# A change to a kernel

A Trainium2 kernel in raw Bass. Each change is traced through the code before it is run; then its result is given, and at the end why.

## The inputs

From the reference program:

~~~python
D_MODEL = 1024
BATCH = 1
SEQ = 256
DEPTH = 1
GRID_W = 64
CTX_LEN = 256
CHUNK = 64
GLA_HEADS = 4
GLA_DK = 64
GLA_DV = 128
GLA_GATE_RANK = 16
GLA_GATE_TAU = 16.0
RET_HEADS = 4
RET_DK = 128
RET_DV = 128
RET_GAMMA_EXP0 = 5
ROPE_BASE = 10000.0
N_EXPERTS = 16
EC_CAPACITY_FACTOR = 2
EXPERT_FF = 1408
N_ADA = 6
EPS = 1e-6
GLA_QK = GLA_HEADS * GLA_DK
GLA_V = GLA_HEADS * GLA_DV
RET_QK = RET_HEADS * RET_DK
RET_V = RET_HEADS * RET_DV
MIX_WIDTH = GLA_V + RET_V
IN_WIDTHS = (GLA_QK, GLA_QK, GLA_V, 2 * GLA_GATE_RANK, GLA_V, RET_QK, RET_QK, RET_V, RET_V)
IN_WIDTH = sum(IN_WIDTHS)
IN_SPLIT_POINTS = tuple(int(p) for p in np.cumsum(IN_WIDTHS)[:-1])
F32 = jnp.float32
DEPTH_2 = 2
D_MIX = D_MODEL
N_MIXERS = 4
GROUP_W = D_MIX // N_MIXERS
N_PARTS = 10
D_IN = N_PARTS * GROUP_W
CONV_A_K = 31
DIFF_HEADS = 4
DIFF_DQK = GROUP_W // (2 * DIFF_HEADS)
DIFF_DV = 2 * DIFF_DQK
ROPE_HALF = DIFF_DQK // 2
Q_BLOCK = 128
CHUNK_2 = 128
SG_GROUPS = 4
CONV_D_K = 3
def setup_inputs(seed=0):
    out = dict(first_inputs(seed))
    for name, value in second_inputs(seed + 1).items():
        if name != "x":
            out[name + "_2"] = value
    return out
def setup_inputs(seed=0):
    import zlib
    import numpy as np
    out = dict(_drawn_inputs(seed))
    spreads = {}
    factors = {'norm1_w': 4.676,
     'gla_gate_b': 5.121,
     'gla_norm_w': 8.0,
     'ret_norm_w': 7.799,
     'norm2_w': 5.976,
     'conv_a_b_2': 8.0,
     'ln_a_g_2': 7.263,
     'ln_a_b_2': 64.0,
     'lam_q1_2': 4.025,
     'lam_k1_2': 5.82,
     'lam_q2_2': 8.0,
     'lam_k2_2': 8.0,
     'subln_g_2': 7.027,
     'sg_ln_g_2': 7.622,
     'sg_ln_b_2': 64.0,
     'sg_b_2': 7.55,
     'norm2_g_2': 3.54}
    for name, (base, spread) in spreads.items():
        noise = np.random.default_rng([zlib.crc32(name.encode()), seed]).standard_normal(out[name].shape)
        drawn = base * np.exp(spread * noise) if base else spread * noise
        out[name] = jnp.asarray(drawn.astype(out[name].dtype))
    for name, factor in factors.items():
        out[name] = (out[name] * factor).astype(out[name].dtype)
    return out
~~~

## The kernel

This version passes the check below. Parts that the changes do not touch are left out, as marked.

~~~python
from contextlib import ExitStack
import numpy as np
import concourse.bass as bass
from concourse import mybir
F32 = mybir.dt.float32
F32R = mybir.dt.float32r
ACT = mybir.ActivationFunctionType
ALU = mybir.AluOpType
AX = mybir.AxisListType
P = 128
T = 256
N2 = 2 * T
D = 1024
KT = D // P
EPS = 1e-6
# ... lines 16 to 25 left out
DQ = 32
# ... lines 27 to 93 left out
def build(nc, ap, out):
    with ExitStack() as ctx:
        TOTAL = 53003
        big = ctx.enter_context(nc.sbuf_tensor("big", [P, TOTAL], F32))
        PB = [ctx.enter_context(nc.psum_tensor(f"bank{i}", [P, 512], F32))[:, :] for i in range(8)]
        BIG_AT = nc.sbuf_base - 4 * TOTAL
        sems = {}
        def S(name):
            if name not in sems:
                sems[name] = ctx.enter_context(nc.semaphore(name))
            return sems[name]
# ... lines 105 to 125 left out
        resid = pers_view("resid", KT, N2)
        h = pers_view("h", KT, N2)
        wr = pers_view("wr", KT, E)
        csil_all = pers_view("csil", 2 * KT * 32 + 10)
# ... lines 130 to 135 left out
        rs = pers_view("rs", N2)
        rm = pers_view("rm", 16)
        w_sq, eps_t = rm[:, 0:8], rm[:, 8:9]
# ... lines 139 to 145 left out
        def v0(name, *dims):
            return view(PERS + names2["v0"][0] + V0_AT[name][0], *dims)
# ... lines 148 to 153 left out
        ident, ones, sel2 = c0("ident", P), c0("ones", P), c0("sel2", 4, 2)
# ... lines 155 to 319 left out
        NWB, WU = 4, KT * P
# ... lines 321 to 361 left out
        def unit1(t, u):
            return t[u % NWB].rearrange("p (k n) -> p k n", k=4)
        def w_unit(n):
# ... lines 365 to 367 left out
            return slot(MLP_SLOT[2 + c], 4, D)[:, :, q * 256:(q + 1) * 256]
        def w_split(t, n, k=KT):
            return t[n % NWB].rearrange("p (k n) -> p k n", k=k)
# ... lines 371 to 394 left out
            def link(ins):
                n[0] += 1
                ins.then_inc(S(name), 1)
                eng.wait_ge(S(name), n[0])
            return link
        def bc(a, axis, shape):
            return a.unsqueeze(axis).to_broadcast(shape)
        def proj1_pairs():
# ... lines 403 to 405 left out
            def tm(dst, p):
                return [(P, 512, 2 * x, 0, "D", dst[:, 2 * x:2 * x + 2, p * 256:(p + 1) * 256], None)
# ... lines 408 to 440 left out
        def proj2_tiles(layer):
# ... lines 442 to 444 left out
            out = [[fm(256, m, "A", tg[:, m, 0:nf], "sigmoid") for m in range(2)]
                   + [fm(0, m, "D", glu[:, m, 0:nf // T, 15:15 + T], ("times", tg[:, m, 0:nf], m)) for m in range(2)],
                   [fm(0, m, "A", tc[:, m, 0:nf], None) for m in range(2)]
                   + [fm(256, m, "D", cx[:, m, 0:nf // T, 1:1 + T], ("times", tc[:, m, 0:nf], m)) for m in range(2)],
                   [fm(0, m, "A", qf[:, m, 0:nf], None) for m in range(2)]
                   + [fm(256, m, "A", kf[:, m, 0:nk], None, nk) for m in range(2)],
                   [(P, nk, True, 0, None, "A", vt[:, m * nk // T:(m + 1) * nk // T, :], None) for m in range(2)]
                   + [fm(256, m, "A", uf[:, m, 0:nf], "gelu") for m in range(2)],
                   [(P, nf, True, 0, None, "A", sv[:, m * nf // T:(m + 1) * nf // T, :], "gelu") for m in range(2)]
# ... lines 454 to 464 stand in the diff
            PROJ2_AT.append(at)
            at += sum(len(g) for g in proj2_tiles(l_))
            OUT2_AT.append(at)
# ... lines 468 to 478 left out
        def n_d(groups):
            return sum(t[5] == "D" for g in groups for t in g)
# ... lines 481 to 511 left out
        def _(sp):
# ... lines 513 to 521 left out
            sp.dma_start(big[:, PERS + names2["v0"][0]:PERS + names2["v0"][0] + V0_N], ap["v0"]).then_inc(S("first_in"), 16)
            sp.dma_start(resid[:, :, 0:T], ap["xT"]).then_inc(S("tokens_in"), 16)
            sp.dma_start(resid[:, :, T:N2], ap["ctxT"]).then_inc(S("tokens_in"), 16)
# ... lines 525 to 590 left out
            def ada2_load(n):
                b = ADA2_BUF[n]
                if n == 5:
                    sp.wait_ge(S("ss"), SS_AT[3] + 1)
# ... lines 595 to 599 left out
            for layer in range(2):
# ... lines 601 to 620 left out
                if layer:
                    sp.wait_ge(S("ss"), SS_AT[5] + 1)
# ... lines 623 to 638 left out
            for q in range(4):
                sp.wait_ge(S("final"), 2 * q + 2)
                sp.dma_start(out[:, 2 * q:2 * q + 2, :], resid[:, 2 * q:2 * q + 2, 0:T]).then_inc(S("stored"), 16)
            sp.wait_ge(S("stored"), 64)
        @block.gpsimd
        def _(pool):
# ... lines 645 to 658 left out
            pool.dma_start(resid[:, :, T:N2], ap["ctx2T"]).then_inc(S("second_in"), 16)
# ... lines 660 to 673 left out
            for v in range(28 + 64):
# ... lines 675 to 678 left out
                elif v < 28:
# ... lines 680 to 685 left out
        def _(pe):
# ... lines 687 to 691 left out
            def mm(o, l, r, start=True, stop=True):
                return nc.tensor.matmul(o, l, r, start=start, stop=stop)
# ... lines 694 to 730 left out
            def ada_step(*chunks):
                ada_columns()
                for i in chunks:
# ... lines 734 to 743 stand in the diff
                    for tt in range(2):
                        for x, t in enumerate(order):
                            m = mm(PB[SS_BANK[k]][:, 2 * tt:2 * tt + 2], sq[:, t, tt * P:(tt + 1) * P], ones[:, 0:2], x == 0, x == 1)
                    m.then_inc(S("ss"), 1)
                    return
                for x, t in enumerate(order):
                    if k == 0:
# ... lines 751 to 760 stand in the diff
                        pe.wait_ge(S("sq_a"), SQ_AT[k] + KT)
                    m = mm(PB[SS_BANK[k]][:, 0:n], ones, sq[:, t, 0:n], x == 0, x == len(order) - 1)
                m.then_inc(S("ss"), 1)
            def spread_rstd(k):
                pe.wait_ge(S("rstd"), COMPACT[k])
# ... lines 766 to 771 stand in the diff
            def bank_free(n):
                if n >= 4:
                    s, v = tiles.emptied(n - 4)
                    pe.wait_ge(s, v)
# ... lines 776 to 788 left out
            norm_sums(0, N2)
# ... lines 790 to 818 left out
            for p, pair in enumerate(proj1_pairs()):
                pe.wait_ge(S("w_lo_ready"), 2 * p + 2 + LEAD)
                for x, (_, N, tt, col, owner, _, _) in enumerate(pair):
# ... lines 822 to 825 left out
                    if tt == "turned":
                        pe.wait_ge(*tiles.emptied(len(proj1_pairs()[0])))
                        for y in range(2):
                            m = nc.tensor.transpose(PB[t % 4][:, y * P:(y + 1) * P], gktm[:, y, col * P:(col + 1) * P], ident)
# ... lines 830 to 854 left out
                if p == 1:
                    q = tiles.add("D")
# ... lines 857 to 1026 left out
                tiles.add("D")
# ... lines 1028 to 1032 left out
                bank_free(tiles.add("D"))
# ... lines 1034 to 1042 left out
            pe.wait_ge(S("tile_out_D"), tiles.owner.count("D"))
# ... lines 1044 to 1102 left out
            def expert_step(i, q):
# ... lines 1104 to 1137 left out
                if q == 5:
                    pe.wait_ge(S("gs_out"), i + 1)
                    mm(PB[4], ident[0:E, i:i + 1].to_broadcast([E, P]), pa).then_inc(S("bc_ps"), 1)
# ... lines 1141 to 1145 left out
            def c_norm_sum():
                for k in range(KT):
                    m = mm(PB[3][:, 0:T], ones, c_mix[:, k, :], k == 0, k == KT - 1)
                m.then_inc(S("ss"), 1)
# ... lines 1150 to 1285 left out
            pe.wait_ge(S("selg_ready"), E)
            scatter(E - 1, 0)
            scatter(E - 1, 1)
            keep_busy(10, 7)
# ... lines 1290 to 1296 stand in the diff
                    keep_busy(4, 5)
                def layer_norm_sums(r):
                    if r == 0:
# ... lines 1300 to 1358 left out
                    if n % 12 and n % 4 == 0:
                        ada_cols(n // 4 - 1)
                    ada_rows(n)
# ... lines 1362 to 1367 stand in the diff
                        pe.wait_ge(S("tile_out_A"), A_TILES_BEFORE[layer] + n_a(proj2_tiles(layer)[:3]))
                        mm(PB[4], c2("rot2", P), qf[:, :, 0:T]).then_inc(S("rope2_ps"), 1)
                        mm(PB[5], c2("rot2", P), kf[:, :, 0:T]).then_inc(S("rope2_ps"), 1)
                    for x, (_, n, tok_major, _, _, owner, _, _) in enumerate(group):
# ... lines 1372 to 1376 left out
                        elif j > 1:
                            unit_product(j, n, tok_major, owner)
                ada_step(ADA2_GAP[layer][0])
                for x in ("A", "D"):
# ... lines 1381 to 1432 left out
                ts = units_begin(20, 4, "D")
# ... lines 1434 to 1450 left out
                for q in range(4, KT):
                    unit_product(20 + q, nf, False, "D")
                pe.wait_ge(*tiles.emptied(OUT2_AT[layer] + 5))
                def context_sums():
# ... lines 1455 to 1457 left out
                    m.then_inc(S("ss"), 1)
                b = dve_split(layer, 28)
                hb = KT + 24 * layer + 2 * KT
                def mlp_pe(i, paired):
# ... lines 1462 to 1482 left out
                    if layer == 0 and paired:
                        pe.wait_ge(S("rms"), 7)
# ... lines 1485 to 1504 left out
        def _(act):
# ... lines 1506 to 1508 left out
            def ada_out(*chunks):
                for i in chunks:
# ... lines 1511 to 1516 left out
                    A(part[:, b % 3, :], PB[ada_bank(i)], ACT.Copy).then_inc(S("ada_part"), 1)
            def norm_sqrt(k, n):
                A(rm[:, 9:10], eps_t, ACT.Sqrt)
                act.wait_ge(S("ss"), SS_AT[k] + 1)
# ... lines 1521 to 1524 left out
                A(rs[:, 0:n], sums, ACT.Sqrt, bias=eps_t, scale=1.0 / D).then_inc(S("rms"), 1)
            def norm_shift(k):
                a = NORMS[k][0]
                layer, _, row = NORM_SETS[a]
                for t in range(KT):
                    act.wait_ge(S("hn"), t + 1)
                    A(h[:, t, 0:T], h[:, t, 0:T], ACT.Identity, bias=modv[:, layer, row - 8 + t, 0:1]).then_inc(S("h_a"), 1)
# ... lines 1532 to 1536 left out
            A(lg[:, 1, :], v0("rdl", 8), ACT.Abs).then_inc(S("exp_log"), 1)
# ... lines 1538 to 1547 left out
            for t in range(4):
                A(h[:, t, :], resid[:, t, :], ACT.Square).then_inc(S("sq_a"), 1)
# ... lines 1550 to 1552 left out
            def w1_high(u):
                if u % 4 == 0:
                    act.wait_ge(S(f"slot_full{u // 4 % 2}"), 16 * (u // 4 % 2 + u // 8 + 1))
                if u >= NWB:
                    act.wait_ge(S("tile_in"), PAIR_END[(u - NWB) // 2])
                A(unit1(w1_hi, u), unit1_raw(u), ACT.Copy).then_inc(S("w_hi_ready"), 1)
# ... lines 1559 to 1576 left out
            for p, pair in enumerate(proj1_pairs()):
                if p == 2:
                    n += 1
                if p == 4:
                    for tt in range(4):
                        act.wait_ge(S("gate_ps"), tt + 1)
                        A(la[:, tt, :], PB[(6, 4)[tt % 2]], ACT.Copy).then_inc(S("gate_out"), 1)
# ... lines 1584 to 1603 left out
                if p == 0:
                    act.wait_ge(S("gate_in"), 32)
                    A(wgz_hi, wgz, ACT.Copy).then_inc(S("wgz_split"), 1)
# ... lines 1607 to 1613 left out
                if p == 6:
                    A(lt, lt, ACT.Ln, bias=1.0).then_inc(S("exp_log"), 1)
                    A(lg[:, 1, :], lg[:, 1, :], ACT.Ln, bias=1.0).then_inc(S("exp_log"), 1)
            act.wait_ge(S("tile_in"), PROJ1_END[-1])
            for n in range(4):
                act.wait_ge(S("decay_ps"), n + 1)
                dst = kw[:, n, :] if n < 2 else ke[:, n - 2, :]
                A(dst, PB[4 + n], ACT.Exp, scale=1 / GATE_TAU).then_inc(S("decay_out"), 1)
            act.wait_ge(S("la_lg_wk"), 2)
            def decays(hh):
                if hh >= 2:
                    act.wait_ge(S("dec_ready"), hh - 1)
                for d in range(2):
                    i_ = A(dec_t[:, hh % 2, d * 512:(d + 1) * 512], c1("rel", 2, 512)[:, d, :], ACT.Exp,
                           scale=lg[:, 0, d * 4 + hh:d * 4 + hh + 1])
# ... lines 1629 to 1638 left out
            A(em, em, ACT.Exp, scale=-1 / GATE_TAU).then_inc(S("decay_out"), 1)
# ... lines 1640 to 1646 left out
            for hp2 in range(2):
                act.wait_ge(S("mixer_ps"), hp2 + 4)
                A(og[:, hp2:GH:2, :], PB[4 + hp2][:, :].rearrange("p (a b) -> p a b", a=2), ACT.Copy).then_inc(S("j_out"), 1)
            for hh in range(RH):
                for d in range(2):
                    i_ = A(rqd[:, hh, d * T:(d + 1) * T], c1("qpos", 2, T)[:, d, :], ACT.Exp,
                           scale=lg[:, 0, d * 4 + hh:d * 4 + hh + 1])
# ... lines 1654 to 1660 left out
            A(rs[:, 0:8], rs[:, 0:8], ACT.Sqrt).then_inc(S("hn_rms"), 1)
            ada_out(20)
            for hh in range(RH):
                act.wait_ge(S("or_ps"), hh + 1)
                A(orr[:, hh, :], PB[6 + hh % 2][:, 0:T], ACT.Copy).then_inc(S("or_out"), 1)
            act.wait_ge(S("hn_step"), 5)
            A(rs[:, 8:16], rs[:, 8:16], ACT.Sqrt).then_inc(S("hn_rms"), 1)
            ada_out(21)
            for mt in range(KT):
                act.wait_ge(S("tile_out_D"), n_d(proj1_tiles()) + 1 + mt + 1)
                A(h[:, mt, 0:T], resid[:, mt, 0:T], ACT.Square).then_inc(S("sq_a"), 1)
# ... lines 1672 to 1676 left out
            for n in range(4):
# ... lines 1678 to 1680 left out
                A(htm_full[:, n % 2, n // 2, :], src, ACT.Copy).then_inc(S("htm_out"), 1)
# ... lines 1682 to 1686 left out
            def gathered(k):
                act.wait_ge(S("xeT_ps"), KT + k + 1)
                A(xeT[:, k, NEAR:E * CAP], PB[k % 4][:, NEAR:E * CAP], ACT.Copy).then_inc(S("xeT_out"), 1)
            C_FUNC = {"gate": ACT.Sigmoid, "u": ACT.Gelu_apprx_tanh, "sv": ACT.Gelu_apprx_tanh}
            C_INTO = {"gate": c_tg, "q": c_q, "k": kf[:, :, T:N2], "cg": c_tc, "u": c_u, "bg": c_bg}
            def expert_step(i, q):
# ... lines 1693 to 1697 left out
                if q == 5:
# ... lines 1699 to 1701 left out
                    A(bcs, PB[4], ACT.Copy).then_inc(S("bcs_out"), 1)
# ... lines 1703 to 1705 left out
                if q == 11:
# ... lines 1707 to 1709 left out
                    A(ye, PB[6][:, 0:256], ACT.Copy).then_inc(S("ye_out"), 1)
            def c_evict(n):
                _, kind, m_ = C_TILES[n]
                act.wait_ge(*c_tile_ready(n))
                bank, func = PB[C_BANK[n]], C_FUNC.get(kind, ACT.Copy)
# ... lines 1715 to 1720 left out
            def c_exps(u):
                act.wait_ge(S("amax"), u + 1)
                for comp in range(2):
                    c_ = 2 * (u % 2) + comp
                    i_ = A(c_E[:, u % 2, comp, :], PB[comp][:, 0:T], ACT.Exp, bias=c_s4[:, 16 + c_:17 + c_],
                           scale=float(DQ) ** -0.5, accum_out=c_s4[:, 20 + c_:21 + c_])
                i_.then_inc(S("exp_done"), 1)
            def c_weights_out(u):
# ... lines 1729 to 1731 left out
                A(c_WT, PB[2][:, 0:T], ACT.Copy).then_inc(S("wt_ready"), 1)
            def ctx_step(step):
                for x, base in enumerate((C_SQ1, C_SQ2)):
                    if step == base:
# ... lines 1736 to 1739 left out
                        A(c_mix[:, 0:4, :], c_x[:, 0:4, :], ACT.Square).then_inc(S("c_sq"), 1)
                    if step == base + 2:
                        act.wait_ge(S("ss"), x + 3)
                        A(c_rs[:, 0, :], PB[3][:, 0:T], ACT.Sqrt, bias=eps_t, scale=1.0 / D).then_inc(S("rms"), 1)
                    if step in (base + 3, base + 4):
                        for t in range(4 * (step - base - 3), 4 * (step - base - 2)):
                            act.wait_ge(S("c_hs"), KT * x + t + 1)
                            A(c_h[:, t, :], c_h[:, t, :], ACT.Identity,
                              bias=modv[:, 1, 24 * x + t, 1:2]).then_inc(S("c_h"), 1)
# ... lines 1749 to 1761 left out
                if step == C_LN - 2:
                    act.wait_ge(S("sv_var"), 1)
                    A(c_s4[:, 12:14], c_s4[:, 12:14], ACT.Sqrt).then_inc(S("sv_std"), 1)
                if step == C_LN + 1:
                    act.wait_ge(S("ln_var"), 1)
                    A(c_rs, c_rs, ACT.Sqrt).then_inc(S("ln_std"), 1)
                if step == C_LN + 2:
                    act.wait_ge(S("ln_out"), 1)
                    for m_ in range(2):
                        i_ = A(c_mix[:, m_, :], c_tg[:, m_, :], ACT.Silu, bias=v2(0, "lab", 2)[:, m_:m_ + 1],
                               scale=v2(0, "lag", 2)[:, m_:m_ + 1])
# ... lines 1773 to 1780 left out
                        A(c_h1[:, r % 2, u_, :], PB[n % 2][:, 0:T], ACT.Relu).then_inc(S("c_relu"), 1)
            for i in range(E):
                for q in range(12):
# ... lines 1784 to 1796 stand in the diff
                    s = j // 4 % 3 if j < 28 else MLP_SEM[0]
                    loads = mlp_loads[layer][s] - (7 - s + 2) // 3 + j // 12 if j < 28 else mlp_loads[layer][s]
                    act.wait_ge(S(f"slot_full{s}"), 16 * (loads + 1))
                if j >= NWB:
                    act.wait_ge(S("tile_in"), PROJ2_AT[layer] + unit_tiles(j - NWB))
                A(proj_split(w_hi, j), proj_unit(layer, j) if j < 28 else w_unit(j - 28), ACT.Copy) \
                    .then_inc(S("w_hi_ready"), 1)
            for layer in range(2):
                nf = T
                k0 = 3 + 2 * layer
                def ada2_out(n):
                    if n % 4 < 3:
                        return
                    act.wait_ge(S("ada2_used"), n + 1)
                    if n > 3:
                        act.wait_ge(S("ada2_cols"), n // 4)
                    A(part2[:, 0:256], PB[7][:, 0:256], ACT.Copy).then_inc(S("ada2_part"), 1)
                def h_high(tiles_):
                    for k in tiles_:
                        A(h_hi[k][:, 0:nf], h[:, k, 0:nf], ACT.Copy).then_inc(S("h_hi_ready"), 1)
# ... lines 1817 to 1831 stand in the diff
                        j = n - PROJ2_AT[layer]
                        if owner == "A":
                            act.wait_ge(S("tile_in"), n + 1)
# ... lines 1835 to 1837 left out
                            scale = float(DQ) ** -0.5 if j in (8, 9) else 1.0
                            total = s4[:, 8 + j - 16:9 + j - 16] if j in (16, 17) else None
                            A(dst, src, FUNC[func], scale=scale, accum_out=total).then_inc(S("tile_out_A"), 1)
                        if j < 18:
                            w_high(layer, j + NWB)
                        n += 1
                        if j == 17:
                            act.wait_ge(S("tile_out_A"), A_TILES_BEFORE[layer] + n_a(proj2_tiles(layer)) - 2)
                            link(A(s4[:, 10:12], s4[:, 8:10], ACT.Copy, scale=-1.0 / GW))
                            for m_ in range(2):
                                i_ = A(sv_dev[:, m_, :], sv[:, m_, :], ACT.Square, bias=s4[:, 10 + m_:11 + m_],
                                       accum_out=s4[:, 12 + m_:13 + m_])
                            link(i_)
                            A(s4[:, 12:14], s4[:, 12:14], ACT.Sqrt, bias=eps_t, scale=1.0 / GW).then_inc(S("sv_std"), 1)
                A(rm[:, 9:10], eps_t, ACT.Exp)
                w_high(layer, 18 + NWB)
                units = attn_units(layer)
                u0 = UNIT_AT[layer]
                def exps(u):
# ... lines 1857 to 1859 left out
                    for comp in range(2):
                        i_ = A(Eb[:, u % 2, comp, :], PB[2 * (u % 2) + comp], ACT.Exp,
                               bias=s4[:, 16 + 2 * (u % 2) + comp:17 + 2 * (u % 2) + comp],
# ... lines 1863 to 1866 left out
                for g in ADA2_GAP[layer]:
                    ada2_out(g)
                for u, (s_, qt, hh) in enumerate(units):
                    if u + 1 < len(units):
                        exps(u + 1)
                    if u == 0:
                        w_high(layer, 19 + NWB)
                    ada2_out(ADA2_UNIT[layer] + u)
                    if u == 7:
                        act.wait_ge(S("ln_var"), layer + 2)
                        A(rs[:, 0:nf], rs[:, 0:nf], ACT.Sqrt).then_inc(S("ln_std"), 1)
# ... lines 1878 to 1880 left out
                    A(weights_to(u), PB[4][:, :].rearrange("p (a b) -> p a b", a=2), ACT.Copy).then_inc(S("wt_ready"), 1)
# ... lines 1882 to 1885 left out
                A(tc, PB[6][:, :].rearrange("p (a b) -> p a b", a=2), ACT.Square).then_inc(S("osq_ready"), 1)
                for g in ADA2_TAIL[layer]:
                    ada2_out(g)
# ... lines 1889 to 1891 left out
                A(rs, PB[4], ACT.Sqrt, bias=eps_t, scale=1.0 / 64).then_inc(S("o_rms"), 1)
                act.wait_ge(S("ln_out"), layer + 2)
                for m_ in range(2):
                    i_ = A(mix[:, m_, 0:nf], acca[:, m_, 0:nf], ACT.Silu,
                           bias=v2(layer, "lab", 2)[:, m_:m_ + 1], scale=v2(layer, "lag", 2)[:, m_:m_ + 1])
# ... lines 1897 to 1901 left out
                for q in range(KT):
                    w_high(layer, 20 + q + NWB)
                    act.wait_ge(S("tile_out_D"), D_TILES_AFTER_OUT[layer] - KT + q + 1)
                    a_, row = NORM_SETS[3 + 2 * layer][0], NORM_SETS[3 + 2 * layer][2]
                    if q == 0:
                        A(r_hi[:, :, T:T + 2], modv[:, a_, row - 8:row, 0:1].to_broadcast([P, KT, 2]), ACT.Copy)
                    A(sq_out[:, q, 0:nf], resid[:, q, 0:nf], ACT.Square).then_inc(S("sq_a"), 1)
                    A(r_hi[:, q, 0:nf], resid[:, q, 0:nf], ACT.Copy, scale=asc[:, 3 + 2 * layer, q, 0:1]) \
                        .then_inc(S("h_hi_ready"), 1)
                    if layer == 0:
                        A(h[:, q, T:N2], resid[:, q, T:N2], ACT.Square).then_inc(S("cx_sq"), 1)
                norm_sqrt(k0 + 1, nf)
                if layer == 0:
                    act.wait_ge(S("ss"), 7)
                    A(rs[:, T:N2], PB[5][:, 0:T], ACT.Sqrt, bias=eps_t, scale=1.0 / D).then_inc(S("rms"), 1)
                def h1_high(i, n):
                    c, q = n // 4, n % 4
                    act.wait_ge(S("h1_sq"), 32 * layer + 8 * i + n + 1)
                    A(h1_hi[c][:, q, 0:nf], h1[:, c, q, 0:nf], ACT.Copy).then_inc(S("h1_hi_ready"), 1)
                def mlp_round(i, last, context=False):
                    for n in range(16):
# ... lines 1923 to 1926 left out
                        if n < 12 or not last:
# ... lines 1928 to 1931 left out
                            A(round_split(w_hi, m), w_unit(m), ACT.Copy).then_inc(S("w_hi_ready"), 1)
# ... lines 1933 to 1938 left out
                        if context and (i, n) in CONTEXT_AT:
                            k = CONTEXT_AT.index((i, n))
                            act.wait_ge(S("cx_scaled"), KT + k + 1)
                            A(h_hi[k][:, T:N2], h[:, k, T:N2], ACT.Identity, bias=modv[:, 2, k, 1:2]).then_inc(S("cx_hi"), 1)
                        if n >= 12 and last:
                            nx = T
                            for dt in (2 * q, 2 * q + 1):
                                act.wait_ge(S("y_out"), 64 * layer + 56 + dt + 1 + 4)
                                A(h[:, dt, 0:nx], resid[:, dt, 0:nx], ACT.Square).then_inc(S("sq_a"), 1)
# ... lines 1948 to 1959 left out
        def _(dve):
# ... lines 1961 to 1964 left out
            def tt(o, a, b, op):
                return V.tensor_tensor(o, a, b, op)
            def norm_apply(k, n, first=0, last_=KT):
                rstd = rstd_ps if k in COMPACT else rs
                a, w, _ = NORMS[k]
                if a is None:
                    for t in range(KT):
                        V.scalar_tensor_tensor(resid[:, t, 0:n], resid[:, t, 0:n],
                                               v0("norms", 8, KT)[:, w, t:t + 1], rstd[:, 0:n], ALU.mult, ALU.mult) \
                            .then_inc(S("final"), 1)
                    return None
                layer, _, row = NORM_SETS[a]
                if k not in SPLIT_NORM:
                    for t in range(KT):
                        i_ = V.scalar_tensor_tensor(h[:, t, 0:T], resid[:, t, 0:T], asc[:, a, t, 0:1], rstd[:, 0:T],
                                                    ALU.mult, ALU.mult)
                        i_.then_inc(S("hn"), 1)
                    return i_
                hh = h_hi if k else hh1
                for t in range(first, last_ + 1):
                    if t < last_:
                        for s_ in range(n // T):
                            c_ = slice(s_ * T, (s_ + 1) * T)
                            i_ = V.scalar_tensor_tensor(h[:, t, c_], resid[:, t, c_], asc[:, a, t, s_:s_ + 1],
                                                        rstd[:, c_], ALU.mult, ALU.mult)
                        i_.then_inc(S("h_scaled"), 1)
                    if t > first:
                        dve.wait_ge(S("h_hi_ready"), H_SPLIT_AT[k] + t)
                        for s_ in range(n // T):
                            c_ = slice(s_ * T, (s_ + 1) * T)
                            i_ = V.scalar_tensor_tensor(h_lo[t - 1][:, c_], h[:, t - 1, c_],
                                                        modv[:, layer, row - 9 + t, s_:s_ + 1],
                                                        hh[t - 1][:, c_].bitcast(F32), ALU.add, ALU.subtract)
                        i_.then_inc(S("h_split"), 1)
            def norm_rest(k, n):
                dve.wait_ge(S("rms"), SS_AT[k] + 1)
                if k in COMPACT:
                    V.reciprocal(rs[:, 0:2], rs[:, 0:2]).then_inc(S("rstd"), 1)
                    dve.wait_ge(S("rstd_ps"), COMPACT[k])
                else:
                    link(V.reciprocal(rs[:, 0:n], rs[:, 0:n]))
                return norm_apply(k, n)
            def add_square(k, t):
                sq = sq_out if ROLLED.get(k) == "out" else h
                dve.wait_ge(S("sq_a"), SQ_AT[k] + t + 1)
                dve.wait_ge(S("sq_d"), SQ_D_AT[k] + t - 1)
                tt(sq[:, 0, 0:T], sq[:, 0, 0:T], sq[:, t, 0:T], ALU.add).then_inc(S("sq_d"), 1)
            TAPS_AT = [0]
            d_out = [n_d(proj1_tiles()) + 1 + KT]
            V.memset(csil_all, 0.0).then_inc(S("set_up"), 1)
            V.memset(eps_t, EPS).then_inc(S("set_up"), 1)
            dve.wait_ge(S("tokens_in"), 32)
            for t in range(4, KT):
                tt(h[:, t, :], resid[:, t, :], resid[:, t, :], ALU.mult).then_inc(S("sq_d"), 1)
# ... lines 2019 to 2037 left out
            dve.wait_ge(S("rms"), 1)
# ... lines 2039 to 2187 left out
            def head_vars(g):
                x = slice(8 * g, 8 * g + 8)
                V.tensor_scalar(rs[:, x], PB[3][:, 128 + 16 * g:144 + 16 * g].rearrange("p (t x) -> p t x", x=2)[:, :, 0],
                                1.0 / P, EPS, ALU.mult, ALU.add).then_inc(S("hn_step"), 1)
            def head_roots(g):
                x = slice(8 * g, 8 * g + 8)
                dve.wait_ge(S("hn_rms"), g + 1)
                link(V.reciprocal(rs[:, x], rs[:, x]))
                tt(view(B1["la"][0] + 1024 * g, 8, P), bc(ident, 1, [P, 8, P]), bc(rs[:, x], 2, [P, 8, P]), ALU.mult) \
                    .then_inc(S("hn_step"), 1)
            def head_mix(g, banks):
                o_, w_, dst = ((og, "gnorm", mix_g), (orr, "rnorm", mix_r))[g]
                for hh in range(4):
                    i_ = V.scalar_tensor_tensor(dst[:, hh, :], o_[:, hh, :], v0(w_, 4)[:, hh:hh + 1],
# ... lines 2202 to 2235 left out
            for mt in range(KT):
                dve.wait_ge(S("tile_in"), n + 1)
                V.scalar_tensor_tensor(resid[:, mt, 0:T], out1_bank(mt), modv[:, 0, 16 + mt, 0:1], resid[:, mt, 0:T],
# ... lines 2239 to 2242 left out
            norm_rest(1, T)
# ... lines 2244 to 2251 left out
            link(V.reciprocal(sm[:, 4:6], sm[:, 2:4]))
# ... lines 2253 to 2270 left out
                            bc(pos[:, x, first:last], 2, [P, n, CAP]), bc(c0("iota32", CAP), 1, [P, n, CAP]), ALU.is_equal)
                i_.then_inc(S("routed"), 1)
            dve.wait_ge(S("router_ps"), 6)
# ... lines 2274 to 2279 stand in the diff
                dve.wait_ge(S("z_ps"), 2 * i + half + 1)
                if i:
                    dve.wait_ge(S("acc_done"), 2 * i)
                for t in range(4 * half, 4 * half + 4):
                    i_ = V.scalar_tensor_tensor(resid[:, t, 0:T], scatter_bank(i, t // 2)[:, (t % 2) * T:(t % 2 + 1) * T],
                                                modv[:, 0, 40 + t, 0:1], resid[:, t, 0:T], ALU.mult, ALU.add)
# ... lines 2286 to 2303 left out
            def c_taps(src, acc, w, x, bias):
                for m_ in range(2):
# ... lines 2306 to 2309 left out
                    elif bias is not None:
                        i_ = V.tensor_scalar(acc[:, m_, :], win, sc, bias[:, m_:m_ + 1], ALU.mult, ALU.add)
# ... lines 2312 to 2323 left out
            def c_weights(u):
                c_ = 20 + 2 * (u % 2)
                dve.wait_ge(S("exp_done"), u + 1)
                link(V.reciprocal(c_s4[:, c_:c_ + 2], c_s4[:, c_:c_ + 2]))
# ... lines 2328 to 2331 left out
            def c_norm_step(x, at):
# ... lines 2333 to 2339 left out
                if at == 2:
                    dve.wait_ge(S("rms"), x + 3)
                    link(V.reciprocal(c_rs[:, 0, :], c_rs[:, 0, :]))
# ... lines 2343 to 2352 left out
            def c_mixer_step(step):
# ... lines 2354 to 2398 left out
                if step == C_LN + 1:
                    dve.wait_ge(S("ln_ps"), 2)
                    V.tensor_scalar(c_rs[:, 0, :], PB[0][:, 0:T], 1.0 / GW, EPS, ALU.mult, ALU.add)
                    dve.wait_ge(S("oss_ps"), 1)
                    V.tensor_scalar(c_rs[:, 1:3, :], PB[1][:, :].rearrange("p (a b) -> p a b", a=2), 1.0 / 64, EPS,
                                    ALU.mult, ALU.add).then_inc(S("ln_var"), 1)
                if step == C_LN + 2:
                    dve.wait_ge(S("ln_std"), 1)
                    link(V.reciprocal(c_rs, c_rs))
# ... lines 2408 to 2425 left out
            def ctx_step(step):
# ... lines 2427 to 2439 left out
                if n is not None and C_TILES[n][0] == "D":
# ... lines 2441 to 2471 left out
                    expert_step(i, q)
                    for step in c_steps_at(12 * i + q):
                        ctx_step(step)
# ... lines 2475 to 2487 stand in the diff
                   proj_split(w_hi, j).bitcast(F32), ALU.subtract).then_inc(S("w_lo_ready"), 1)
            for layer in range(2):
                nf, ns = T, 1
                k0 = 3 + 2 * layer
                def h_low(x):
                    k = MIX_ORDER[x]
                    dve.wait_ge(S("h_hi_ready"), 2 * KT + 24 * layer + x + 1)
# ... lines 2495 to 2511 stand in the diff
                    w_low(1, 3)
                V.tensor_scalar(s4[:, 62:63], v2(layer, "subg", 1), 1.0 - LAM_INIT[layer], None, ALU.mult)
                n = PROJ2_AT[layer]
# ... lines 2515 to 2517 left out
                def taps(src, acc, w, first, last, bias):
                    for x in range(first, last):
                        for m in range(2):
# ... lines 2521 to 2524 left out
                            elif bias is not None:
                                i_ = V.tensor_scalar(acc[:, m, :], win, sc, bias[:, m:m + 1], ALU.mult, ALU.add)
# ... lines 2527 to 2532 left out
                for g, group in enumerate(proj2_tiles(layer)[:2]):
                    for x, (M, N, _, _, _, owner, dst, func) in enumerate(group):
                        if owner == "D":
# ... lines 2536 to 2543 left out
                        w_low(layer, 4 * g + x + NWB)
# ... lines 2545 to 2548 left out
                for j in range(8, 16):
                    w_low(layer, j + NWB)
                    conv_a(3 * j - 16, 3 * j - 13)
                for x, src in enumerate((qf, kf)):
# ... lines 2553 to 2557 left out
                    if x == 0:
                        link(i_)
                        w_low(layer, 16 + NWB)
                i_.then_inc(S("qk2_ready"), 1)
                w_low(layer, 17 + NWB)
# ... lines 2563 to 2575 left out
                def mixer_step(u):
                    if u < 4 and layer == 0:
                        dve.wait_ge(S("r1_ready"), 1)
                        for t in (2 * u, 2 * u + 1):
                            V.scalar_tensor_tensor(resid[:, t, 0:T], resid[:, t, 0:T], v0("norms", 8, KT)[:, 2, t:t + 1],
                                                   rs[:, T:N2], ALU.mult, ALU.mult).then_inc(S("x_in2"), 1)
                    if u == 0:
# ... lines 2583 to 2585 left out
                        link(V.reciprocal(s4[:, 12:12 + nt], s4[:, 12:12 + nt]))
# ... lines 2587 to 2597 left out
                    if u == 3:
                        w_low(layer, 18 + NWB)
# ... lines 2600 to 2653 left out
                def raw_low(k):
                    dve.wait_ge(S("h_hi_ready"), H_SPLIT_AT[k0 + 1] + k + 1)
# ... lines 2656 to 2663 left out
                def modulation2(x):
                    dve.wait_ge(S("ada2_cols"), 3 * x + 3)
                    rows = slice(24 * x, 24 * x + 24)
                    tt(modv[:, 2, rows, :], PB[7][:, 256 + 48 * x:304 + 48 * x].rearrange("p (a b) -> p a b", b=2),
                       bc(v0("bada", 3, 48)[:, 2, rows], 2, [P, 24, 2]), ALU.add).then_inc(S("mod_out"), 1)
# ... lines 2669 to 2684 left out
                dve.wait_ge(S("rms"), SS_AT[k0 + 1] + 1)
# ... lines 2686 to 2708 left out
                def mlp_round(i, last, context=False):
                    for n in range(16):
# ... lines 2711 to 2713 left out
                        if context and i == 0 and n == 9:
                            dve.wait_ge(S("rms"), 7)
# ... lines 2716 to 2722 left out
                        if n < 8:
# ... lines 2724 to 2727 left out
                            tt(h1[:, c, q, 0:nf], up_bank(q)[:, 0:nf], rs[:, 0:nf], ALU.mult).then_inc(S("h1_scaled"), 1)
# ... lines 2729 to 2732 left out
                        if n < 12 or not last:
                            m = (n + NWB) % 16
                            dve.wait_ge(S("w_hi_ready"), split_no(layer, 28) + 16 * i + n + NWB + 1)
# ... lines 2736 to 2753 left out
def pack_inputs(inputs):
    I = {k: np.asarray(v) for k, v in inputs.items()}
# ... lines 2756 to 2764 left out
    norms = [I["norm1_w"][0], I["norm2_w"][0], I["final_norm_w"], I["norm1_g_2"][0], I["norm1_g_2"][1],
# ... lines 2766 to 2831 left out
~~~

## The check

Each version is built for the chip and then run in the instruction-level simulator with its race detector on. The run must end, and the outputs must be finite and agree with the reference within bounds. A version can fail by a data race, a semaphore race, a deadlock, NaN or inf, wrong values, a read of memory that it has not written, or a refusal by the build. The simulator fills memory that was never written with NaN and refuses most reads of bytes that still belong to an earlier tile.

## Change 1, to the kernel above

~~~diff
--- before.py
+++ after.py
@@ -454,11 +454,13 @@
                    + [fm(256, m, "A", bgf[:, m, 0:nf], None) for m in range(2)]]
             return out
         sq_out, ROLLED = view(B4["E"][0], KT, T), {1: "h", 4: "out", 5: "h", 6: "out", 7: "h"}
-        SQ_AT = {0: 0, 1: 4, 3: 12, 4: 24, 5: 32, 6: 40, 7: 48}
-        SQ_D_AT = {0: 0, 1: 4, 3: 10, 4: 16, 5: 22, 6: 28, 7: 34}
+        SQ_AT = {0: 0, 1: 4, 3: 12, 4: 18, 5: 26, 6: 34, 7: 42}
+        SQ_D_AT = {0: 0, 1: 4, 3: 10, 4: 12, 5: 18, 6: 24, 7: 30}
         SS_BANK = {0: 4, 1: 0, 3: 4, 4: 4, 5: 0, 6: 4, 7: 0}
-        COMPACT = {1: 1, 5: 2, 7: 3}
+        COMPACT = {1: 1, 3: 2, 5: 3, 7: 4}
         rstd_ps = PB[4][:, T:N2]
+        w_pair = csil_all[:, 0:2 * KT].rearrange("p (t x) -> p t x", x=2)
+        pair_sums = PB[4][:, 0:4].rearrange("p (a b) -> p a b", b=2)
         SS_AT = {0: 0, 1: 1, 3: 4, 4: 5, 5: 7, 6: 8, 7: 9}
         PROJ2_AT, OUT2_AT, at = [], [], PROJ1_END[-1] + KT
         for l_ in range(2):
@@ -734,10 +736,18 @@
                     ada_rows(i)
             def norm_sums(k, n):
                 sq = sq_out if ROLLED.get(k) == "out" else h
-                if k == 0:
-                    order = range(KT)
-                else:
-                    order = [0, 1, 2, 3, 7, 4] if k == 3 else [0, 7]
+                order = range(KT) if k == 0 else [0, 7]
+                if k == 3:
+                    for t in range(KT):
+                        if t < 6:
+                            pe.wait_ge(S("sq_a"), SQ_AT[3] + t + 1)
+                        else:
+                            pe.wait_ge(S("sq_d"), SQ_D_AT[3] + t - 5)
+                        for tt in range(2):
+                            m = mm(pair_sums[:, tt, :], sq[:, t, tt * P:(tt + 1) * P], w_pair[:, t, :],
+                                   t == 0 and tt == 0, t == KT - 1 and tt == 1)
+                    m.then_inc(S("ss"), 1)
+                    return
                 if k in COMPACT:
                     pe.wait_ge(S("sq_d"), SQ_D_AT[k] + 6)
                     pe.wait_ge(S("sq_a"), SQ_AT[k] + KT)
@@ -751,10 +761,6 @@
                         pe.wait_ge(S("sq_a"), min(t + 1, 4))
                         if t >= 4:
                             pe.wait_ge(S("sq_d"), t - 3)
-                    elif k == 3:
-                        pe.wait_ge(S("sq_a"), SQ_AT[3] + (2 * t + 2 if t < 4 else 12))
-                        if t >= 4:
-                            pe.wait_ge(S("sq_d"), SQ_D_AT[3] + (4 if t == 7 else 6))
                     elif t == 0:
                         pe.wait_ge(S("sq_d"), SQ_D_AT[k] + 6)
                     else:
@@ -766,6 +772,10 @@
                 for tt in range(2):
                     m = mm(rstd_ps[:, tt * P:(tt + 1) * P], rs[:, tt:tt + 1].to_broadcast([P, P]), ident)
                 m.then_inc(S("rstd_ps"), 1)
+                if k == 3:
+                    for tt in range(2):
+                        m = mm(PB[4][:, tt * P:(tt + 1) * P], rs[:, 2 + tt:3 + tt].to_broadcast([P, P]), ident)
+                    m.then_inc(S("r1_ps"), 1)
             def keep_busy(n, bank):
                 for _ in range(n):
                     mm(PB[bank][:, 0:P], ones, ident)
@@ -1290,7 +1300,7 @@
             for layer in range(2):
                 nf = T
                 k0 = 3 + 2 * layer
-                norm_sums(k0, N2 if layer == 0 else T)
+                norm_sums(k0, T)
                 if layer:
                     keep_busy(4, 5)
                     spread_rstd(5)
@@ -1362,6 +1372,7 @@
                 for n in ADA2_FIRST[layer]:
                     ada_step(n)
                 if layer == 0:
+                    spread_rstd(3)
                     keep_busy(10, 6)
                 for g, group in enumerate(proj2_tiles(layer)):
                     if g == 4:
@@ -1784,13 +1795,11 @@
                     expert_step(i, q)
                     for step in c_steps_at(12 * i + q):
                         ctx_step(step)
+            A(rm[:, 9:10], eps_t, ACT.Sqrt)
             for half in range(2):
                 act.wait_ge(S("acc_done"), 2 * E - 1 + half)
-                for t in range(4 * half, 4 * half + 4):
+                for t in range(4 * half, (4, 6)[half]):
                     A(h[:, t, 0:T], resid[:, t, 0:T], ACT.Square).then_inc(S("sq_a"), 1)
-                    if half == 0:
-                        A(h[:, t, T:N2], resid[:, t, 0:T], ACT.Square, scale=v0("norms", 8, KT)[:, 2, t:t + 1]) \
-                            .then_inc(S("sq_a"), 1)
             FUNC = {None: ACT.Copy, "silu": ACT.Silu, "gelu": ACT.Gelu_apprx_tanh, "sigmoid": ACT.Sigmoid}
             def w_high(layer, j):
                 if j % 4 == 0:
@@ -1817,15 +1826,15 @@
                 if layer:
                     norm_sqrt(k0, T)
                 if layer == 0:
-                    for j in range(NWB):
+                    w_high(0, 0)
+                    act.wait_ge(S("rr_var"), 1)
+                    A(rs[:, 0:4], rs[:, 0:4], ACT.Sqrt).then_inc(S("rms"), 1)
+                    for j in range(1, NWB):
                         w_high(0, j)
-                    A(rm[:, 9:10], eps_t, ACT.Sqrt)
-                    act.wait_ge(S("rr_var"), 1)
-                    A(rs[:, 0:T], rs[:, 0:T], ACT.Sqrt).then_inc(S("rms"), 1)
-                    ada2_out(0)
-                    A(rs[:, T:N2], PB[4][:, 0:T], ACT.Sqrt, bias=eps_t, scale=1.0 / D).then_inc(S("r1_std"), 1)
-                    ada2_out(1)
                 norm_high(k0)
+                if layer == 0:
+                    act.wait_ge(S("r1_ps"), 1)
+                    A(rs[:, T:N2], PB[4][:, 0:T], ACT.Copy).then_inc(S("r1_ready"), 1)
                 n = PROJ2_AT[layer]
                 for group in proj2_tiles(layer):
                     for M, N, tok_major, _, _, owner, dst, func in group:
@@ -2274,6 +2283,8 @@
             V.tensor_copy(pa[:, 0:T], PB[6][0:E, 0:T]).then_inc(S("routed"), 1)
             modulation(len(BATCHES), [(1, 0, 48)], 3)
             scales(2, 3)
+            V.memset(w_pair[:, :, 0], 1.0 / D)
+            V.tensor_scalar(w_pair[:, :, 1], w_sq, 1.0 / D, None, ALU.mult)
             link(tt(asc[:, 2, :, 0:1], asc[:, 2, :, 0:1], v0("norms", 8, KT)[:, 2, :].unsqueeze(2), ALU.mult))
             dve.wait_ge(S("routed"), 9)
             def accumulate(i, half):
@@ -2475,13 +2486,8 @@
             accumulate(E - 1, 0)
             accumulate(E - 1, 1)
             dve.wait_ge(S("acc_done"), 2 * E)
-            for t in range(4, KT):
-                V.scalar_tensor_tensor(h[:, t, T:N2], resid[:, t, 0:T], w_sq[:, t:t + 1], resid[:, t, 0:T],
-                                       ALU.mult, ALU.mult).then_inc(S("sq_d"), 1)
-            dve.wait_ge(S("sq_a"), SQ_AT[3] + 11)
-            for t in (5, 6):
-                dve.wait_ge(S("sq_d"), SQ_D_AT[3] + t - 1)
-                tt(h[:, 4, :], h[:, 4, :], h[:, t, :], ALU.add).then_inc(S("sq_d"), 1)
+            for t in range(6, KT):
+                tt(h[:, t, 0:T], resid[:, t, 0:T], resid[:, t, 0:T], ALU.mult).then_inc(S("sq_d"), 1)
             def w_low(layer, j):
                 dve.wait_ge(S("w_hi_ready"), split_no(layer, j + 1))
                 tt(proj_split(w_lo, j), proj_unit(layer, j) if j < 28 else w_unit(j - 28),
@@ -2495,17 +2501,18 @@
                     tt(h_lo[k][:, 0:nf], h[:, k, 0:nf], h_hi[k][:, 0:nf].bitcast(F32), ALU.subtract) \
                         .then_inc(S("h_split"), 1)
                 if layer == 0:
-                    for j in range(2):
-                        w_low(0, j)
                     dve.wait_ge(S("ss"), SS_AT[3] + 1)
-                    link(V.tensor_scalar(rs[:, T:N2], PB[4][:, 0:T], EPS / D, EPS * EPS, ALU.mult, ALU.add))
-                    V.scalar_tensor_tensor(rs[:, 0:T], PB[4][:, T:N2], 1.0 / D, rs[:, T:N2], ALU.mult, ALU.add) \
+                    link(V.tensor_scalar(rs[:, 2:4], pair_sums[:, :, 0], EPS, None, ALU.add))
+                    V.scalar_tensor_tensor(rs[:, 0:2], rs[:, 2:4], EPS, pair_sums[:, :, 1], ALU.mult, ALU.add) \
                         .then_inc(S("rr_var"), 1)
+                    w_low(0, 0)
+                    dve.wait_ge(S("rms"), SS_AT[3] + 1)
+                    V.reciprocal(rs[:, 0:4], rs[:, 0:4]).then_inc(S("rstd"), 1)
+                    w_low(0, 1)
+                    dve.wait_ge(S("rstd_ps"), COMPACT[3])
+                    norm_apply(3, T)
                     w_low(0, 2)
-                    norm_rest(3, T)
                     w_low(0, 3)
-                    dve.wait_ge(S("r1_std"), 1)
-                    V.reciprocal(rs[:, T:N2], rs[:, T:N2]).then_inc(S("r1_ready"), 1)
                 else:
                     w_low(1, 2)
                     norm_rest(k0, T)
~~~

### Trace

1. The diff, hunk by hunk.
- Constants: `SQ_AT` and `SQ_D_AT` move for k ≥ 4; `COMPACT` gains 3; new views `w_pair` (`csil_all[:, 0:16]`) and `pair_sums` (`PB[4][:, 0:4]`).
- PE `norm_sums(3)`: 16 matmuls into `pair_sums`, waits on `sq_a`, `sq_d`; increments `ss`. The old k == 3 waits go.
- PE `spread_rstd`: for k == 3, two more matmuls into `PB[4][:, 0:256]`; new semaphore `r1_ps`.
- PE: `norm_sums(k0, T)`; `spread_rstd(3)` after the `ADA2_FIRST[0]` steps.
- ACT: the Sqrt warm-up moves up; squares only for t = 0..5.
- ACT layer 0: Sqrt on `rs[:, 0:4]`; `ada2_out(0)`, `ada2_out(1)` and `r1_std` removed; copy of `PB[4][:, 0:T]` to `rs[:, T:N2]`, which increments `r1_ready`.
- DVE: `memset` and `tensor_scalar` fill `w_pair`.
- DVE: squares for t = 6, 7 only.
- DVE layer 0: compact variance, reciprocal on `rs[:, 0:4]`, `norm_apply(3, T)` reading `rstd_ps`.

2. Counts of `sq_a` and `sq_d`. ACT squares `range(0, 4)` and `range(4, 6)`: 6 increments, 12 + 6 = 18 = `SQ_AT[4]`; the later entries add 8 each (26, 34, 42). DVE gives 2: 10 + 2 = 12 = `SQ_D_AT[4]`, then 18, 24, 30. PE waits `sq_a` ≥ 13 at t = 0 and ≥ 18 at t = 5, `sq_d` ≥ 11 at t = 6 and ≥ 12 at t = 7. Each value names the producer of that tile. `rstd` and `rstd_ps` run 1 (k = 1), 2 (k = 3), 3, 4, as in `COMPACT`.

3. Accumulation in `pair_sums`. Does one start flag serve two column groups? `t == 0 and tt == 0` starts once and clears the bits of bank 4 on all four quadrants (M = 128). At t = 0, tt = 1, columns 2:4 have clear bits and are overwritten; later matmuls add. The Trainium skill, "PSUM — Partial Sum Buffer", gives this idiom for groups on disjoint columns, and columns 0:2 and 2:4 are disjoint.

4. Arithmetic. Column 0 is mean(x²), column 1 is mean(w²x²). `rs[:, 2:4]` = m0 + EPS; `rs[:, 0:2]` = EPS·(m0 + EPS) + m1. The old lines gave EPS·m0 + EPS² + m1, the same value. Each DVE instruction has one PSUM input. `rs[:, T:N2]` ends as 1/sqrt(m0 + EPS), as before.

5. Who writes `w_pair` before PE reads it? DVE writes both columns, well before the squares whose `sq_d` and `acc_done` counts gate `norm_sums(3)`; `acc_done` comes from later DVE instructions. The two writes cover interleaved, disjoint elements. The earlier readers of `csil_all[:, 0:16]`, and any later reader such as `ada_rows` for the `ada2` steps, are left out, as is the writer of `w_sq`; nothing is concluded there.

6. Removed `ada2_out(0)` and `ada2_out(1)`. With n % 4 = 0 and 1, `if n % 4 < 3: return` fires, so no instruction and no wait goes with them. The removed `dve.wait_ge(S("r1_std"), 1)` did matter: it put the ACT read of bank 4 and the DVE reads of bank 4 in one chain that ended in `r1_ready`.

7. The chain up to the spread. DVE waits `ss` ≥ 5, reads `pair_sums`, increments `rr_var`; ACT Sqrt raises `rms` to 5; DVE waits `rms` ≥ 5 and raises `rstd` to 2; PE waits `rstd` ≥ 2 before writing bank 4. The `pair_sums` reads therefore finish before columns 0:256 are overwritten. For deadlock: DVE `w_low(0, 0)` needs `w_high(0, 0)`, issued before the ACT `rr_var` wait; `w_low(0, 1)` needs `w_high(0, 1)`, just after the Sqrt. PE's `ada_step` calls before `spread_rstd(3)` have bodies left out. The printed waits form no cycle.

8. PE writes of bank 4 against DVE reads of bank 4. `spread_rstd(3)` issues four matmuls:
- m1, m2: `rstd_ps[:, 0:128]`, `rstd_ps[:, 128:256]`, that is `PB[4]` columns 256:512; m2 raises `rstd_ps` to 2.
- m3, m4: `PB[4][:, 0:128]`, `PB[4][:, 128:256]`; m4 raises `r1_ps` to 1.

No wait stands between `m.then_inc(S("rstd_ps"), 1)` and m3. On DVE, `dve.wait_ge(S("rstd_ps"), COMPACT[3])` is met by m2, and `norm_apply(3, T)` then reads `rstd[:, 0:T]` with `rstd = rstd_ps`, since 3 is now in `COMPACT`: eight `scalar_tensor_tensor` reads of columns 256:512 of bank 4, all 128 partitions. Does DVE wait for m4? `r1_ps` is waited on only by ACT. Does PE wait for DVE before m3? It does not. The bytes differ (0:256 against 256:512), but the Trainium skill, "PSUM — Partial Sum Buffer", states that any two engines on one bank × quadrant collide, disjoint columns included, and that PSUM is to be guarded by bank. m3 and m4 are unordered against the first DVE read at t = 0. This is a bank conflict that the semaphores leave open on every schedule.

9. ACT copy of bank 4 against the same DVE reads. `A(rs[:, T:N2], PB[4][:, 0:T], ACT.Copy)` follows `norm_high(k0)` and waits `r1_ps` ≥ 1. The body of `norm_high` is left out; DVE increments `h_scaled` after each t, and if the function waits for the eighth, the read against read is closed. Not decided from the printed lines.

10. SBUF side of that copy. It writes `rs[:, 256:512]`; PE reads `rs[:, 0:4]`, disjoint columns. Its consumer `mixer_step` keeps `dve.wait_ge(S("r1_ready"), 1)`, and `r1_ready` still has one increment.

11. The next PE write of bank 4. `keep_busy(10, 6)` uses bank 6. At g == 4 `mm(PB[4], c2("rot2", P), ...)` waits for `tile_out_A` through the third group; those ACT copies come after the new copy in the ACT queue, which the Trainium skill, "TensorE: Matmul & The Clock Gate", lists as strict FIFO. The q and k tiles also need all eight `h_split` results, which follow the DVE reads of `rstd_ps`. That write is ordered after both readers.

12. Legality. The moving operand `w_pair[:, t, :]` is fp32 SBUF with N = 2, the shape of `ones[:, 0:2]` in the compact path; `rs[:, 2 + tt:3 + tt].to_broadcast([P, P])` is SBUF, and every matmul output lies inside one bank. No space is added, and of semaphores one, `r1_ps`, comes in while one, `r1_std`, goes.

13. Weighing. Counts, accumulation flags and arithmetic agree (steps 2 to 4), and no cycle shows (step 7). Step 8 finds PE writes m3 and m4 to bank 4 with no order against the DVE reads of `rstd_ps` in the same bank, missing on every schedule. Step 9 is a possible second conflict in that bank, and the reuse of `csil_all` in step 5 is undecided. The forecast is that the race detector reports the bank 4 conflict at the start of layer 0, before any output is compared.

Verdict before the run: it fails with a data race (chance of passing: 27 in 100).

### Result

The version failed with a data race.

~~~text
PsumBankConflict: PSUM bank conflict (core 0): DVE READ(bank4) and the earlier PE WRITE(bank4) both use PSUM bank 4, partitions 0-31, and nothing orders them: the earlier instruction is PE instruction #4421 and engine DVE is only synchronized with PE instructions through #4419.
Prior Instruction I-6115 :  PE Matmult out=[dt.float32@bank4_set+128:[[512, 128], [1, 128]]] in=[dt.float32@big_set+46392:[[53003, 128], [1, 128]], dt.float32@big_set+52478:[[53003, 128], [0, 128]]] start_tensor_calc=True stop_tensor_calc=True tile_size=(128, 128) tile_position=(0, 0)  update:S[r1_ps]++1
Current Instruction I-13120 : DVE TensorScalarPtr wait:S[rstd_ps]>=2 out=[dt.float32@big_set+42296:[[53003, 128], [1, 256]]] in=[dt.float32@big_set+38200:[[53003, 128], [1, 256]], dt.float32@big_set+52411:[[53003, 128], [1, 1]], dt.float32@bank4_set+256:[[512, 128], [1, 256]]] op0=AluOpType.mult reverse0=False op1=AluOpType.mult reverse1=False apply_transpose=False is_tensor_scalar_addr=False is_scalar_tensor_tensor=True is_tensor_tensor_scan=False negate_second_output=False  update:S[h_scaled]++1
~~~

## Trying a fix

Step 8 found this fault. PE instruction #4421 is m4, updating `r1_ps`; DVE's `S[rstd_ps]>=2` reaches only #4419, which is m2. DVE needs a wait on `r1_ps` before `norm_apply(3, T)`: m4 is last in PE order, so one count covers all four writes.

~~~diff
--- before.py
+++ after.py
@@ -2511,4 +2511,5 @@
                     w_low(0, 1)
                     dve.wait_ge(S("rstd_ps"), COMPACT[3])
+                    dve.wait_ge(S("r1_ps"), 1)
                     norm_apply(3, T)
                     w_low(0, 2)
~~~

Both readers of bank 4 then start after m4. The four matmuls need nothing from DVE beyond `rstd`, raised before the new wait, so no cycle arises, and no count or space changes. Two risks remain from the trace: the ACT copy may overlap DVE reads if `norm_high` does not wait for the eighth `h_scaled`; and `w_pair` may overwrite `csil_all` values still needed. A pass is more likely than not. Chance of passing: 76 in 100.

The patched version passed the check.

The run confirms that the added wait orders these bank 4 accesses; on a chip the patched version was not run. The patch cures the fault: DVE starts reading only after m4. It gives up the overlap of the DVE reads with m3 and m4. Issuing m3 and m4 ahead of m1 and m2 would be another place to mend, since `rstd_ps` would then stand on the last of the four; that order was not run. `r1_ps` would then no longer cover m1 and m2 for the ACT copy, unless `norm_high`, which is left out, orders it. The forecast's two risks guess at left-out lines, and neither made this run fail.

## Why change 1 failed

The rule is that two engines may not use one PSUM bank × quadrant without an order, even on disjoint columns. The check enforces it, and the page cited in step 8 states it.

Before the change, 3 was not in `COMPACT`: `norm_apply(3, T)` took its factor from `rs` in SBUF, and `spread_rstd` issued nothing after the `rstd_ps` increment.

A chip would be harmed when the accesses overlap in time: the same page reports `PSUM_COLLISION`, status 1004 and wrong read data. This version on a chip is not run.

The trace in hindsight. Step 8 decided it. Step 6 overrates the removed `r1_std` wait: `rr_var` already ordered the old ACT read of bank 4 after the DVE reads. What the wait itself did was hold back the old DVE reciprocal of `rs[:, T:N2]`, and so `r1_ready`, until ACT had written those columns. The change removes that reciprocal as well.

Steps 5, 7 and 9 left points open on left-out lines, and the `h_split` claim of step 11 rested on them. The patched version keeps the `w_pair` writes and the waits of step 7, so in the simulator the reuse of `csil_all` and those waits cause no failure.

It also keeps the ACT copy on `PB[4]`, and the added wait does not order that copy against the DVE reads. The check passed, so the possible second conflict of step 9 did not show; the order likely comes from the left-out body of `norm_high`.

To carry over. When matmuls are appended after the one that carries a semaphore increment, check whether they write a PSUM bank × quadrant that the waiter on that semaphore goes on to read or write. If they do, that increment does not order the two; another wait, or moving the increment to the last of those matmuls, can. Disjoint columns of the same bank × quadrant do not separate two engines.
